# A change to a kernel

A Trainium2 kernel in raw Bass. Each change is traced through the code before it is run; then its result is given, and at the end why.

## The inputs

From the reference program:

~~~python
D_MODEL = 1024
BATCH = 1
SEQ = 256
DEPTH = 2
GLA_HEADS = 4
GLA_DK = 64
GLA_DV = 128
GLA_RANK = 16
GLA_TAU = 16.0
GLA_CHUNK = 64
DIFF_HEADS = 4
DIFF_DH = 64
DIFF_DV = 2 * DIFF_DH
Q_BLOCK = 128
A_QK = GLA_HEADS * GLA_DK
A_V = GLA_HEADS * GLA_DV
B_QK = DIFF_HEADS * 2 * DIFF_DH
B_V = DIFF_HEADS * DIFF_DV
EVEN_IN = 2 * A_QK + 2 * A_V + GLA_RANK + 2 * B_QK + B_V
EVEN_MIX = A_V + B_V
DIL_PATTERNS = ((128, 1), (512, 4), (2048, 16))
DIL_GROUPS = 3
DIL_HEADS = 4
DIL_DH = 128
ODD_IN = DIL_GROUPS * 3 * DIL_HEADS * DIL_DH
ODD_MIX = DIL_HEADS * DIL_DH
D_FF = 2816
CONV_W = 3
EPS = 1e-6
N_EVEN = (DEPTH + 1) // 2
N_ODD = DEPTH // 2
POOL_WINDOWS = (2, 4, 8, 16)
N_POOL_GROUPS = len(POOL_WINDOWS)
POOL_GROUP_DIM = D_MODEL // 8
POOL_DIM = N_POOL_GROUPS * POOL_GROUP_DIM
N_HEADS = D_MODEL // 128
QK_NOPE = 64
QK_ROPE = 32
V_DIM = 64
Q_LORA = 384
KV_LORA = 256
ROPE_THETA = 10000.0
ATTN_DIM = N_HEADS * V_DIM
D_FF_2 = 4 * D_MODEL
N_MOD = 6
def setup_inputs(seed=0):
    out = dict(first_inputs(seed))
    for name, value in second_inputs(seed + 1).items():
        if name != "x":
            out[name + "_2"] = value
    return out
def setup_inputs(seed=0):
    import zlib
    import numpy as np
    out = dict(_drawn_inputs(seed))
    spreads = {}
    factors = {'norm_ffn': 3.012,
     'ev_b_a': 3.027,
     'ev_gla_gain': 6.297,
     'ev_dq_gain': 4.661,
     'ev_dk_gain': 5.014,
     'ev_lq1': 6.112,
     'ev_lk1': 8.0,
     'ev_diff_gain': 4.82,
     'od_q_gain': 8.0,
     'od_k_gain': 8.0,
     'ffn_conv_b': 6.172,
     'ln1_g_2': 8.0,
     'ln2_g_2': 6.445,
     'b_ada_2': 3.816,
     'q_norm_g_2': 8.0,
     'w_uq_2': 2.796,
     'kv_norm_g_2': 8.0,
     'w_uk_2': 3.297,
     'pool_scale_2': 8.0,
     'final_g_2': 7.891,
     'ev_lq2': 5.002,
     'ev_lk2': 8.0}
    for name, (base, spread) in spreads.items():
        noise = np.random.default_rng([zlib.crc32(name.encode()), seed]).standard_normal(out[name].shape)
        drawn = base * np.exp(spread * noise) if base else spread * noise
        out[name] = __import__('jax').numpy.asarray(drawn.astype(out[name].dtype))
    for name, factor in factors.items():
        out[name] = (out[name] * factor).astype(out[name].dtype)
    return out
~~~

## The kernel

This version passes the check below. Parts that the changes do not touch are left out, as marked.

~~~python
import itertools
from contextlib import ExitStack
import numpy as np
import concourse.bass as bass
from concourse import mybir
P = 128
TOK = 256
D = 1024
KB = D // P
FF1, FF2 = 2816, 4096
EPS = 1e-6
F32 = mybir.dt.float32
# ... lines 13 to 18 left out
RAW, SPLIT, RELU = 3, 3, 3
# ... lines 20 to 22 left out
CHUNK = 2048
NEG = -1e30
EXP_LN, EXP_TANH = "natural_log_exp_and_others", "exp_and_others"
# ... lines 26 to 38 stand in the diff
    def cols(a, n):
        return list(range(a, a + n))
# ... lines 41 to 43 left out
    for name, base, tm in (("bq0", o["bq"], 0), ("ar", o["ar"], 0), ("bk0", o["bk"], 0), ("bv0", o["bv"], 1), ("bq1", o["bq"] + 256, 0),
# ... lines 45 to 49 left out
    def out_proj(tag, src, op="O"):
# ... lines 51 to 99 left out
    at, bank = 0, {}
# ... lines 101 to 167 left out
def build(nc, xT, stream, ada, cond, consts_d, params_d, positions, out):
    CH, _ = linear_chunks()
    BY = {x["name"]: x for x in CH}
# ... lines 171 to 173 left out
    with ctx:
        def sb(name, shape, dt=F32, stack=ctx):
            return stack.enter_context(nc.sbuf_tensor(name, shape, dt))
        def sem(name):
            return ctx.enter_context(nc.semaphore(name))
        consts = sb("consts", [P, sizes["consts"]])
        params = sb("params", [P, sizes["params"]])
        def col(name, a=0, n=None):
            kind, at, size = where[name]
# ... lines 183 to 188 left out
        low = [sb(f"low{i}", [P, CHUNK], F32R) for i in range(SPLIT)]
# ... lines 190 to 193 left out
        small = sb("small", [P, 64])
# ... lines 195 to 199 left out
        rn = sb("rn", [P, TOK])
# ... lines 201 to 226 left out
        W = [f(f"W{i}", [P, TOK]) for i in range(2)]
# ... lines 228 to 236 left out
        sb("below", [P, TOP_WORDS], F32, top)
        crow = sb("crow", [P, D], F32, top)
        top.close()
        adaln = ExitStack()
        adaw = [sb(f"adaw{i}", [P, 2, D], F32, adaln) for i in range(3)]
        third = ExitStack()
        sb("below_third", [P, 11264], F32, third)
# ... lines 244 to 249 stand in the diff
        AL = f("act_low", [P, 22, TOK], F32R)
        cg = [f(f"gate{i}", [P, 2, TOK]) for i in range(2)]
        cv = [f(f"val{i}", [P, 2, TOK]) for i in range(2)]
        ffn.close()
        odd = ExitStack()
        f = lambda n, s, d=F32: sb(n, s, d, odd)
# ... lines 256 to 258 left out
        DS = [f(f"DS{i}", [P, 3 * TOK]) for i in range(2)]
# ... lines 260 to 282 left out
        za = f("za", [P, KB, TOK])
        zb = f("zb", [P, KB, TOK])
        MS = [f(f"MS{i}", [P, TOK]) for i in range(2)]
# ... lines 286 to 290 left out
        BH = f("act2_high", [P, 32, TOK], F32R)
        BL = f("act2_low", [P, 32, TOK], F32R)
        rl = [f(f"relu{i}", [P, 2, TOK]) for i in range(RELU)]
        adax = [f(f"adax{i}", [P, 2, D]) for i in range(2)]
        ffn2.close()
        ps = [ctx.enter_context(nc.psum_tensor(f"bank{i}", [P, 2, TOK], F32)) for i in range(8)]
# ... lines 297 to 311 left out
        S = {n: sem(n) for n in names}
# ... lines 313 to 317 left out
            FILLS[name] = total
            total += pairs
# ... lines 320 to 330 stand in the diff
            if i == 3:
# ... lines 332 to 336 left out
        def gain_and_shift(i):
            if i == 8:
                return col("final_g"), None
            if i < 4:
                return col("norm_mix" if i % 2 == 0 else "norm_ffn", 8 * (i // 2), 8), None
            l, which = (i - 4) // 2, i % 2
            return gmod[:, l, which, :], mod[:, l, 24 * which:24 * which + 8]
        DIFF_U, GLA_U, DIFF_QK = (4, 5), (6, 7), (1, 3)
        UNIT_SUMS, KV_AT = {6: TB, 8: TB}, (SB0, SB1, TB)
        UNIT_AT = {4: OB, 5: OB, 6: SB0, 7: SB1}
        MIX_ORDER = (4, 5, 6, 7, 0, 1, 2, 3)
# ... lines 348 to 354 left out
        def st_(name, i=0):
            order.append((name, i))
# ... lines 357 to 363 left out
                st_(kind, u)
# ... lines 365 to 371 stand in the diff
                        st_("high", name)
                else:
                    c(name, split=not held)
                if pair > behind:
                    st_("sumsq", (i, behind))
# ... lines 377 to 383 stand in the diff
                    st_("low_half", ("odo1", n - 2))
                if held:
# ... lines 386 to 395 stand in the diff
            st_("xg", (0, p))
# ... lines 397 to 399 left out
        c("bq0"), c("ar"), st_("ar")
# ... lines 401 to 489 left out
        for l in range(2):
# ... lines 491 to 495 left out
            pair = [((l, 2 * n), (l, 2 * n + 1)) for n in range(8)]
# ... lines 497 to 528 left out
            at = itertools.count(16)
# ... lines 530 to 535 left out
        for stage, i in order:
            if stage == "chunk":
                done = BY[i]["n"]
# ... lines 539 to 542 left out
        def bank_of(ch, i=0):
            return ch["bank"][i]
# ... lines 545 to 551 stand in the diff
                return S["ar_copied"], 1
            if name in units:
# ... lines 554 to 608 left out
        def _(sp):
# ... lines 610 to 612 left out
            for ch in CH:
                n, w = ch["n"], ch["width"]
                if n == RAW:
# ... lines 616 to 619 left out
                    sp.dma_start(posi[:], positions.to_broadcast([P, TOK])).then_inc(S["pos_in"], 16)
# ... lines 621 to 637 left out
        def _(pe):
# ... lines 639 to 643 left out
                    pe.wait_ge(*free_after.pop(b))
            HIGH_OF = {S["operand_low"]: S["operand_high"], S["cq_low"]: S["cq_high"], S["ckv_low"]: S["ckv_high"],
# ... lines 646 to 652 stand in the diff
                    return S["operand_low"], lambda k: FILLS["mix0"] + MIX_ORDER.index(k) // 2 + 1
                if name in ("up0v0", "up1g0"):
                    return S["operand_low"], lambda k: FILLS["n1" if name[2] == "0" else "n3"] + k // 2 + 1
                if name == "od001":
                    return S["operand_low"], lambda k: FILLS["n2"] + k // 2 + 1
                if name == "odo0":
                    return S["operand_low"], lambda k: FILLS["mix1"] + k // 2 + 1
# ... lines 660 to 666 stand in the diff
                    return S["cq_low"], lambda k: int(name[3]) + 1
                if name.startswith("uk"):
# ... lines 669 to 671 left out
                if name.startswith("pp") and name.endswith("0"):
                    return S["y_low"], lambda k: 2 * int(name[2]) + k // 2 + 1
                if name.startswith("pa") and name.endswith("_0"):
# ... lines 675 to 681 stand in the diff
                return None
            def chunk(name):
                ch = BY[name]
                n, rows, width = ch["n"], ch["rows"], ch["width"]
                wh, wl = high[n % SPLIT], low[n % SPLIT]
                act = "A" if ch["op"] == "A" and name[0] == "d" else "B" if ch["op"] == "A" else ch["op"]
# ... lines 688 to 694 stand in the diff
                if n:
                    pe.wait_ge(S["low_ready"], n + 1)
                else:
                    pe.wait_ge(S["first_low"], 1)
                if ch["first"]:
                    for i in range(ch["banks"]):
                        claim(bank_of(ch, i))
# ... lines 702 to 706 left out
                def need(k):
                    nonlocal seen
                    if waits is not None and waits[1](k) > seen:
# ... lines 710 to 726 stand in the diff
                        if at == 0 and name in BEHIND_NORM:
                            pe.wait_ge(S["first_high"], BEHIND_NORM.index(name) + 1)
                        else:
                            pe.wait_ge(HIGH_OF[waits[0]], waits[1](some[-1]))
                        for k in some:
# ... lines 732 to 748 stand in the diff
                    for t in range(2):
                        for i, k in enumerate(rows):
                            need(k)
                            o = (ps[bank_of(ch)][:, t, :] if ncols == 256 else
                                 ps[bank_of(ch, t)][:].rearrange("p a b -> p (a b)"))
                            w = slice(i * ncols, (i + 1) * ncols)
                            tk = slice(t * P, (t + 1) * P)
                            pe.matmul(o, ol[:, k, tk], wh[:, w], start=i == 0, stop=False)
                            pe.matmul(o, oh[:, k, tk], wl[:, w], start=False, stop=False)
                            mm = pe.matmul(o, oh[:, k, tk], wh[:, w], start=False, stop=i == len(rows) - 1)
                elif waits is not None and waits[0] in HIGH_OF and not ch["diag"]:
                    mm = high_part_first(MIX_ORDER if ch["op"] == "M" else list(rows))
                else:
                    blocks = range(len(parts))
                    turns = MIX_ORDER if ch["op"] == "M" else rows
# ... lines 764 to 771 left out
                    for i, k, b in steps:
# ... lines 773 to 775 left out
                        one = ch["first"] and (ch["diag"] or k == turns[0]) and (ch["apart"] or b % 2 == 0)
# ... lines 777 to 779 left out
                        mm = pe.matmul(o, wh[:, w], oh[:, k, :], start=False, stop=end, skip_group_check=True)
                        if ch["halves"] and end and b == 0:
                            mm.then_inc(S["half_done"], 1)
                        if name.startswith("pa") and end and b == 1:
                            mm.then_inc(S["merge_half"], 1)
                mm.then_inc(S["products_done"], 1)
# ... lines 786 to 788 left out
            def sumsq(a):
# ... lines 790 to 794 left out
                if i == 0:
                    pe.wait_ge(S["ones_in"], 16)
                    for pair in range(4):
                        pe.wait_ge(S["squares_paired"], pair + 1)
                        mm = pe.matmul(total, col("ones"), h[:, 2 * pair, :], start=pair == 0, stop=pair == 3)
                    mm.then_inc(S["sumsq_ready"], 1)
# ... lines 801 to 832 left out
            def la_(_):
# ... lines 834 to 836 left out
                for b in range(2):
                    mm = pe.matmul(ps[TB][:, b, :], col("w_a2", b * P, P)[0:16], ar[:], start=True, stop=True)
                mm.then_inc(S["la_done"], 1)
                free_after[TB] = (S["la_biased"], 1)
            def ket(_):
                pe.wait_ge(S["gla_k"], 1)
                claim(TB)
                for t in range(2):
                    for b in range(2):
                        mm = pe.transpose(ps[TB][:, t, b * P:(b + 1) * P], la[:, b, t * P:(t + 1) * P], col("ident"))
                mm.then_inc(S["ket_done"], 1)
                free_after[TB] = (S["ket_copied"], 1)
            def gla_att(_):
                claim(SB0)
                claim(SB1)
                for b in range(2):
                    for t in range(2):
                        tk = slice(t * P, (t + 1) * P)
                        for half in range(2):
                            r = slice(64 * half, 64 * half + 64)
                            mm = pe.matmul(ps[(SB0, SB1)[half]][:, b, tk], kd[r, b, tk], qd[r, b, tk],
# ... lines 858 to 862 left out
            def gla_kv(_):
                pe.wait_ge(S["ket_copied"], 1)
                pe.wait_ge(S["va_ready"], 2)
                for some in ((0, 1), (2,)):
                    for cc in some:
                        claim(KV_AT[cc])
                    for b in range(2):
                        for half in range(2):
                            for cc in some:
# ... lines 872 to 874 left out
                                mm = pe.matmul(ps[KV_AT[cc]][64 * half:64 * half + 64, 0, b * P:(b + 1) * P],
# ... lines 876 to 981 left out
            def dil_p2(_):
                claim(OB)
                for groups in ((0, 1), (2,)):
# ... lines 985 to 988 left out
                    for u in range(4, 8):
# ... lines 990 to 992 left out
                        for g in groups:
                            for kt in range(qt + 1):
                                mm = pe.matmul(ps[OB][:, hh % 2, qt * P:(qt + 1) * P],
# ... lines 996 to 1006 left out
            def wide(a):
# ... lines 1008 to 1011 left out
                blocks = range(3) if which == 0 else range(3, 5)
                for k in blocks:
                    mm = pe.matmul(ps[NB][:, 0, :], col("ones"), za[:, k, :], start=k == blocks[0], stop=k == blocks[-1])
                mm.then_inc(S["wide_sums"], 1)
# ... lines 1016 to 1038 left out
            def mla_t(a):
# ... lines 1040 to 1044 left out
                for kt in range(u % 2 + 1):
                    mm = pe.transpose(ps[TB][:, u % 2, kt * P:(kt + 1) * P], MS[u % 2][:, kt * P:(kt + 1) * P],
                                      col("ident"))
                mm.then_inc(S["mla_turned"], 1)
                if u % 2:
                    free_after[TB] = (S["mla_copied"], U + 1)
            def mla_p(a):
# ... lines 1052 to 1058 left out
                for qt, kt in ((0, 0), (1, 0), (1, 1)):
                    for side in range(2):
                        hh = 2 * m + side
                        mm = pe.matmul(ps[bank][64 * side:64 * side + 64, m % 2, qt * P:(qt + 1) * P],
                                       mv[:, kt, hh * 64:(hh + 1) * 64], MT[2 * side + qt][:, kt * P:(kt + 1) * P],
                                       start=kt == 0, stop=kt == qt)
                mm.then_inc(S["mla_pv"], 1)
# ... lines 1066 to 1076 left out
        def _(act):
            chain, split_to = [0], [0]
            def link(ins):
                chain[0] += 1
                ins.then_inc(S["act_chain"], 1)
                act.wait_ge(S["act_chain"], chain[0])
            def high_upto(n):
                while split_to[0] <= min(n, NCH - 1):
# ... lines 1085 to 1090 left out
                    at = w // 2 if m == 0 else 0
# ... lines 1092 to 1094 left out
            def squares_of(u, src):
                if u >= 2:
                    act.wait_ge(S["unit_sums"], u - 1)
                act.activation(sq[u % 2][:], src, ACT.Square).then_inc(S["unit_squares"], 1)
            def unit(u):
# ... lines 1100 to 1104 left out
                act.activation(rb[u % 2][:], rb[u % 2][:], ACT.Exp, scale=-0.5).then_inc(S["unit_rstd"], 1)
            def chunk(name):
                ch = BY[name]
                n = ch["n"]
                if ch["halves"]:
                    return
# ... lines 1111 to 1117 stand in the diff
                    j = int(name[2]) * 256
                    act.activation(va[:, :, j:j + 256], ps[b][:], ACT.Copy).then_inc(S["va_ready"], 1)
                elif name in units:
                    squares_of(units[name], src[:])
                elif name in ("bv0", "bv1"):
                    j = int(name[2]) * 256
                    act.activation(vb[:, :, j:j + 256], ps[b][:], ACT.Copy).then_inc(S["vb_ready"], 1)
# ... lines 1125 to 1138 left out
                elif name.startswith("od") and name[2] != "o":
                    hp, g, q = (int(v) for v in name[2:])
                    if q == 2:
                        act.activation(dv[hp][g][:], ps[b][:], ACT.Copy).then_inc(S["dv_ready"], 1)
                    else:
# ... lines 1144 to 1150 stand in the diff
                    act.activation(za[:, 3:5, :], ps[b][:], ACT.Square).then_inc(S["wide_squares"], 1)
                elif name[0] == "u" and name[1].isdigit():
                    j = int(name[2])
                    act.activation(up[:, 2 * j:2 * j + 2, PAD:], ps[b][:], ACT.Copy).then_inc(S["u_ready"], 1)
# ... lines 1155 to 1160 left out
                elif name.startswith("uqr"):
                    act.activation(qr[:], ps[b][:], ACT.Copy).then_inc(S["qr_copied"], 1)
# ... lines 1163 to 1170 left out
                elif name.startswith("wp"):
                    l = int(name[2])
                    for g in range(4):
                        ins = act.activation(p1[:, g, PAD:], ps[bank_of(ch, g // 2)][:, g % 2, :], ACT.Copy,
                                             scale=col("pool_scale", 4 * l + g, 1))
                        if g % 2:
                            ins.then_inc(S["y_ready"], 1)
                elif name.startswith("fa"):
# ... lines 1179 to 1185 stand in the diff
                        act.wait_ge(S["merged"], 4 * l + p + 1)
                        act.activation(OH[:, 2 * p:2 * p + 2, :], h[:, 2 * p:2 * p + 2, :], ACT.Copy, scale=0.5)\
                            .then_inc(S["operand_high"], 1)
            def high_after(name):
                if BY[name]["n"] not in BEFORE_NORM.values():
                    high_upto(BY[name]["n"] + SPLIT)
            def first_split(_):
                act.wait_ge(S["first_in"], 16)
                act.activation(high[0][:, 0:CHUNK // 2], raw[0][:, 0:CHUNK // 2], ACT.Copy).then_inc(S["first_half"], 1)
            def times_gain(i, k):
# ... lines 1196 to 1210 stand in the diff
                i, p = a
                if i == 0:
                    act.wait_ge(S[f"x_in{p // 2}"], 16)
# ... lines 1214 to 1229 stand in the diff
                else:
                    act.wait_ge(S["x_updated"], 4 * (i - 1) + p + 1)
                act.activation(h[:, 2 * p:2 * p + 2, :], x[:, 2 * p:2 * p + 2, :], ACT.Square)\
                    .then_inc(S["squares_ready"], 1)
            def norm(i):
# ... lines 1235 to 1239 left out
                act.activation(rn[:], rn[:], ACT.Exp, scale=-0.5).then_inc(S["rstd_ready"], 1)
                if i < 8:
                    _, shift = gain_and_shift(i)
# ... lines 1243 to 1251 left out
                    for p in range(1, 4):
                        act.wait_ge(S["normed"], 4 * i + p + 1)
                        if shift is None:
                            ins = rounded(2 * p, 2)
                        else:
                            rounded(2 * p, 1)
                            ins = rounded(2 * p + 1, 1)
# ... lines 1259 to 1265 stand in the diff
                act.wait_ge(S["late_in"], 32)
            def turns(_):
# ... lines 1268 to 1271 left out
            def lam(_):
                act.wait_ge(S["lam_sums"], 1)
                act.activation(small[:, 4:6], small[:, 2:4], ACT.Exp).then_inc(S["lam_exp"], 1)
            def ar_(_):
                act.activation(ar[:], ps[OB][0:16, 0, :], ACT.Copy).then_inc(S["ar_copied"], 1)
# ... lines 1277 to 1285 left out
            def la_exps(_):
                act.wait_ge(S["la_diff"], 1)
                act.activation(eb[:], bc[:], ACT.Exp, scale=1 / 16).then_inc(S["gate_exps"], 1)
                act.activation(enb[:], bc[:], ACT.Exp, scale=-1 / 16).then_inc(S["gate_exps"], 1)
                act.activation(ebl[:], ebl[:], ACT.Exp, scale=1 / 16).then_inc(S["gate_exps"], 1)
            def ket(_):
                act.wait_ge(S["ket_done"], 1)
                act.activation(keT[:], ps[TB][:], ACT.Copy).then_inc(S["ket_copied"], 1)
# ... lines 1294 to 1307 left out
            def softmax_exp(scores, sums, src, neg_max, total, scale, inc):
                act.wait_ge(*scores)
                act.activation(src, src, ACT.Exp, bias=neg_max, scale=scale, accum_out=total).then_inc(inc, 1)
# ... lines 1311 to 1317 left out
            def diff_t(u):
# ... lines 1319 to 1322 left out
                act.activation(WT[u % 4][:, 0:nk], ps[TB][:, u % 2, 0:nk], ACT.Copy).then_inc(S["diff_copied"], 1)
# ... lines 1324 to 1328 left out
            def dil_t(a):
# ... lines 1330 to 1334 left out
                act.activation(DT[hh % 3][qt][:, 3 * part:3 * part + 3, :], ps[TB][:].rearrange("p a b -> p (a b)")[:, 0:384]
                               .rearrange("p (a b) -> p a b", a=3), ACT.Copy).then_inc(S["dil_copied"], 1)
            def dil_o(hp):
                act.wait_ge(S["dil_pv"], hp + 4)
                act.activation(YH[:, 2 * hp:2 * hp + 2, :], ps[OB][:], ACT.Copy).then_inc(S["operand_high"], 1)
            def ada_cond(_):
                act.dma_start(crow[:], cond.to_broadcast([P, D])).then_inc(S["c_in"], 16)
# ... lines 1342 to 1356 left out
            def act_(a):
                l, j = a
                act.wait_ge(S["act_mul"], 11 * l + j + 1)
                act.activation(AH[:, 2 * j:2 * j + 2, :], cg[j % 2][:], ACT.Copy).then_inc(S["act_high"], 1)
                if j == 10:
                    act.preload_act_table_set(EXP_LN)
            def act2(a):
                l, p = a
                act.wait_ge(S["sq_done"], 16 * l + p + 1)
                act.activation(BH[:, 2 * p:2 * p + 2, :], rl[p % RELU][:], ACT.Copy).then_inc(S["act2_high"], 1)
            def kr_(l):
                act.activation(kr[:], ps[bank_of(BY[f"cq{l}b"], 1)][0:32, 0, :], ACT.Copy).then_inc(S["kr_copied"], 1)
# ... lines 1369 to 1401 left out
            def mla_t(a):
# ... lines 1403 to 1407 left out
                act.activation(MT[u % 4][:, 0:nk], ps[TB][:, u % 2, 0:nk], ACT.Copy).then_inc(S["mla_copied"], 1)
            def mla_p(a):
                l, m = a
                if m % 2:
                    i = m // 2
                    act.wait_ge(S["mla_pv"], 4 * l + m + 1)
                    act.activation(SCH[:, 2 * i:2 * i + 2, :], ps[MLA_OUT[i]][:], ACT.Copy).then_inc(S["att_high"], 1)
# ... lines 1415 to 1423 left out
            stages = dict(chunk=chunk, high=high_after, first_split=first_split, xg=xg, square=square, norm=norm, late=late, dil_o=dil_o, mla_p=mla_p, unit=unit,
                          turns=turns, lam=lam, ar=ar_, la=la_, la_exps=la_exps, ket=ket,
# ... lines 1426 to 1433 left out
        def _(dve):
            chain, split_to = [0], [0]
            def link(ins):
                chain[0] += 1
                ins.then_inc(S["dve_chain"], 1)
                dve.wait_ge(S["dve_chain"], chain[0])
            def low_upto(n):
                while split_to[0] <= min(n, NCH - 1):
# ... lines 1442 to 1446 left out
                    at = w // 2 if m == 0 else 0
                    dve.tensor_tensor(low[m % SPLIT][:, at:w], raw[m % RAW][:, at:w], high[m % SPLIT][:, at:w],
                                      ALU.subtract).then_inc(S["low_ready"], 1)
# ... lines 1450 to 1486 left out
            def xg(a):
                i, p = a
                if i == 0:
# ... lines 1490 to 1493 left out
                    g, _ = gain_and_shift(0)
# ... lines 1495 to 1506 stand in the diff
                for i, k in enumerate((6, 7)):
# ... lines 1508 to 1512 left out
                    o = ps[bank_of(ch, i)][:, 0, :]
# ... lines 1514 to 1537 left out
            def chunk(name):
                ch = BY[name]
                n, b = ch["n"], bank_of(ch)
                if ch["halves"]:
                    halves_to_x(ch)
                    return
                src = first_out if name in FIRST else ps[b]
# ... lines 1545 to 1552 stand in the diff
                    dve.wait_ge(S["products_done"], n + 1)
                if name == "aq":
# ... lines 1555 to 1620 left out
            def norm(i):
                dve.wait_ge(S["rstd_ready"], i + 1)
                if i == 8:
                    for p in range(4):
                        dve.wait_ge(*xg_landed(i, p))
                        dve.tensor_tensor(h[:, 2 * p:2 * p + 2, :], XG[p][:], rn[:].rearrange("p (a b) -> p a b", a=1)
                                          .to_broadcast([P, 2, TOK]), ALU.mult).then_inc(S["normed"], 1)
                    return
                _, shift = gain_and_shift(i)
# ... lines 1630 to 1632 left out
                def pair(p):
# ... lines 1634 to 1639 left out
                def low_of(p):
                    dve.wait_ge(S["operand_high"], FILLS[f"n{i}"] + p + 1)
                    if shift is None:
                        ins = dve.tensor_tensor(OL[:, 2 * p:2 * p + 2, :], XG[p][:, 0:2, :], OH[:, 2 * p:2 * p + 2, :],
                                                ALU.subtract)
                    else:
                        for k in (2 * p, 2 * p + 1):
                            ins = dve.scalar_tensor_tensor(out=OL[:, k, :], in0=XG[p][:, k % 2, :], scalar=shift[:, k:k + 1],
                                                           in1=OH[:, k, :], op0=ALU.add, op1=ALU.subtract)
                    ins.then_inc(S["operand_low"], 1)
                pair(0), pair(1), low_of(0), pair(2), low_of(1)
# ... lines 1651 to 1657 stand in the diff
            def lam(_):
                dve.wait_ge(S["params_in"], 16)
# ... lines 1660 to 1662 left out
                dve.reduce_sum(small[:, 2:4], lt, AX.X).then_inc(S["lam_sums"], 1)
# ... lines 1664 to 1667 left out
            def la_(_):
# ... lines 1669 to 1678 left out
                dve.tensor_tensor(ebl[:].rearrange("p b (c t) -> p (b c) t", c=4), b4[:, :, 63:64].to_broadcast([P, 8, 64]),
                                  b4, ALU.subtract).then_inc(S["la_diff"], 1)
            def unit(u):
# ... lines 1682 to 1684 left out
                if u < 4:
                    hp, k = u // 2, u % 2
                    src = ps[bank_of(BY[("bq0", "bk0", "bq1", "bk1")[u]])]
# ... lines 1688 to 1695 left out
                else:
                    hp, g, k = (u - 8) // 6, (u - 8) % 6 // 2, u % 2
                    src = ps[bank_of(BY[f"od{hp}{g}{k}"])] if u > 8 else first_out
# ... lines 1699 to 1727 left out
            def mix(a):
                p, i = a
                dve.wait_ge(S["operand_high"], FILLS["mix0"] + i + 1)
                dve.tensor_tensor(XL[:, 2 * p:2 * p + 2, :], h[:, 2 * p:2 * p + 2, :], XH[:, 2 * p:2 * p + 2, :],
                                  ALU.subtract).then_inc(S["operand_low"], 1)
# ... lines 1733 to 1810 left out
            def wide(a):
                l, which = a
                i = 2 * l + which
# ... lines 1814 to 1820 stand in the diff
                    dve.wait_ge(S["cq_high"], l + 1)
                    dve.tensor_tensor(SQL[:, 0:3, :], zb[:, 0:3, :], SQH[:, 0:3, :], ALU.subtract)\
                        .then_inc(S["cq_low"], 1)
                else:
                    for k in range(2):
                        ins = dve.scalar_tensor_tensor(out=zb[:, 3 + k, :], in0=ps[bank_of(BY[f"ckv{l}"])][:, k, :],
# ... lines 1827 to 1849 left out
            def y_(l):
                for i in range(2):
                    dve.wait_ge(S["y_high"], 2 * l + i + 1)
                    dve.tensor_tensor(SQL[:, 2 * i:2 * i + 2, :], p1[:, 2 * i:2 * i + 2, PAD:],
                                      SQH[:, 2 * i:2 * i + 2, :], ALU.subtract).then_inc(S["y_low"], 1)
# ... lines 1855 to 1887 left out
        def _(pool):
            chain = [0]
            def link(ins):
                chain[0] += 1
                ins.then_inc(S["pool_chain"], 1)
                pool.wait_ge(S["pool_chain"], chain[0])
            def trig(_):
                magic = 12582912.0
                turns = cosT
# ... lines 1897 to 1935 left out
            def krot(l):
                pool.wait_ge(S["krope_done"], l + 1)
                zero_pads(l)
                src = kr[:].rearrange("p (a b) -> p a b", a=1).to_broadcast([32, 8, TOK])
# ... lines 1940 to 1979 left out
    one = np.float32(1.0)
# ... lines 1981 to 2000 left out
        _, at, n = where[name]
# ... lines 2002 to 2009 left out
    def put(name, v, at=0):
        _, c0, n = where[name]
        a[:v.shape[0], c0 + at:c0 + at + v.shape[1]] = v
    put("b_a", by_feature(np.asarray(i["ev_b_a"]).reshape(-1)[HEADS_IN_HALVES]))
    for name, src in (("norm_mix", "norm_mix"), ("norm_ffn", "norm_ffn"),
                      ("gla_gain", "ev_gla_gain"), ("diff_gain", "ev_diff_gain"), ("od_q_gain", "od_q_gain"),
                      ("od_k_gain", "od_k_gain"), ("ln1", "ln1_g_2"), ("ln2", "ln2_g_2"), ("b_ada", "b_ada_2"),
                      ("q_norm", "q_norm_g_2"), ("kv_norm", "kv_norm_g_2"), ("pool_scale", "pool_scale_2"),
                      ("final_g", "final_g_2")):
        put(name, by_feature(i[src]))
    for name, src in (("dq_gain", "ev_dq_gain"), ("dk_gain", "ev_dk_gain")):
# ... lines 2021 to 2032 left out
    for ch in chunks:
# ... lines 2034 to 2046 left out
    _, total = linear_chunks()
# ... lines 2048 to 2063 left out
~~~

## The check

Each version is built for the chip and then run in the instruction-level simulator with its race detector on. The run must end, and the outputs must be finite and agree with the reference within bounds. A version can fail by a data race, a semaphore race, a deadlock, NaN or inf, wrong values, a read of memory that it has not written, or a refusal by the build. The simulator fills memory that was never written with NaN and refuses most reads of bytes that still belong to an earlier tile. The race detector takes semaphore waits and drains, with what follows from them, as order. Queue order serves between TensorE's matmuls and transposes, except in the row-tile case below; on another engine it does not order a compute instruction's write after an earlier compute instruction's read, whatever the distance. It also counts as data races, when nothing orders them, two engines on one PSUM bank and 32-partition quadrant, reads included; two matmuls from different row tiles of one tiling mode into one bank and quadrant; and two Pool instructions in which different Q7 cores both read or both write the same 16 partitions, the cores being counted from each operand's start partition. A wait on an engine's compute instruction covers its earlier compute instructions. Most reads of SBUF or PSUM bytes last written under another tensor's name are refused, padding included.

## Change 1, to the kernel above

~~~diff
--- before.py
+++ after.py
@@ -26,13 +26,15 @@
 TWO_PI_PARTS = (6.28125, 0.0019302368164062500, 0.0000050703630862)
 HALVES = ["evo3", "odo3"] + [f"{tag}_3_{i}" for tag, n in (("down0", 3), ("down1", 3), ("fb0", 4), ("fb1", 4))
                              for i in range(n)] + ["wo0_3", "wo1_3"]
+FIRST = {'up0g0': 1, 'od000': 2, 'cq0a': 4, 'fa0_0': 5, 'fa1_0': 7}
+SHIFTED = ('cq0a', 'fa0_0', 'fa1_0')
 def linear_chunks():
     c = []
     def add(name, src, rows, cols, first=True, last=True, tm=False, diag=False, op="O"):
         ncols = len(cols)
         nb = max(1, ncols // 256) if not diag else 2
         halves = name in HALVES
-        apart = halves or ncols == 160
+        apart = halves or ncols == 160 or name in SHIFTED
         c.append(dict(name=name, src=src, rows=list(rows), cols=cols, first=first, last=last, tm=tm,
                       diag=diag, op=op, banks=2 if apart else nb, apart=apart, halves=halves and last,
                       width=ncols * (1 if diag else len(rows))))
@@ -244,6 +246,11 @@
         GH2 = sb("third_high", [P, KB, TOK], F32R, third)
         GL2 = sb("third_low", [P, KB, TOK], F32R, third)
         third.close()
+        fifth = ExitStack()
+        sb("below_fifth", [P, 11264], F32, fifth)
+        GH4 = sb("fifth_high", [P, KB, TOK + 2], F32R, fifth)
+        GL4 = sb("fifth_low", [P, KB, TOK + 2], F32R, fifth)
+        fifth.close()
         ffn = ExitStack()
         f = lambda n, s, d=F32: sb(n, s, d, ffn)
         AH = f("act_high", [P, 22, TOK], F32R)
@@ -320,11 +327,20 @@
         order = []
         units = {"bq0": 0, "bk0": 1, "bq1": 2, "bk1": 3}
         MLA_OUT = (OB, NB)
-        FIRST = {"up0g0": 1, "od000": 2}
-        GAIN_HIGH = (None, AH[:, 13:21, :], GH2)
-        GAIN_LOW = (None, AL[:, 13:21, :], GL2)
+        RANK = {i: n + 1 for n, i in enumerate(FIRST.values())}
+        def in_tail(t):
+            return t[:].rearrange("p a b -> p (a b)")[:, 22 * TOK:22 * TOK + KB * (TOK + 2)]\
+                .rearrange("p (a b) -> p a b", a=KB)
+        GAIN_HIGH = {1: AH[:, 13:21, :], 2: GH2, 3: AH[:, 13:21, :], 4: GH4, 5: in_tail(BH), 7: in_tail(BH)}
+        GAIN_LOW = {1: AL[:, 13:21, :], 2: GL2, 3: AL[:, 13:21, :], 4: GL4, 5: in_tail(BL), 7: in_tail(BL)}
+        def gain_high(i, k):
+            return GAIN_HIGH[i][k // 4][:, k % 4, :] if i == 6 else GAIN_HIGH[i][:, k, :]
+        def gain_low(i, k):
+            return GAIN_LOW[i][k // 4][:, k % 4, :] if i == 6 else GAIN_LOW[i][:, k, :]
+        def shift_columns(tiles, i, k):
+            return (tiles[i][k // 4] if i == 6 else tiles[i])[:, :, TOK:TOK + 2]
         first_out = h[:, 0:2, :]
-        BEHIND_NORM = ("bq0", "up0v0", "od001", "up1g0", "cq0a", "fa0_0", "cq1a", "fa1_0")
+        BEHIND_NORM = ('bq0', 'up0v0', 'od001', 'up1g0', 'cq0b', 'fa0_1', 'cq1a', 'fa1_1')
         def xg_landed(i, p):
             if i == 0 and p >= 2:
                 return S["xg_pool"], p - 1
@@ -365,7 +381,7 @@
         def projection(names, i, after=None):
             pair = behind = 0
             for n, name in enumerate(names):
-                held = name in ("down0_3_1",)
+                held = name in ('down0_3_1', 'down1_3_1')
                 if i == 3 and n:
                     c(name, split=False)
                     if n < 3:
@@ -377,7 +393,7 @@
                     behind += 1
                 if BY[name]["last"]:
                     st_("square", (i, pair)), st_("square_add", (i, pair))
-                    if i == 3 or pair < 3 or i in (1, 2):
+                    if pair < 3 or i in RANK:
                         st_("xg", (i, pair))
                     pair += 1
                 if i == 3 and n >= 2:
@@ -386,10 +402,10 @@
                     st_("high", name)
                 if after is not None:
                     after()
-            if i >= 3:
+            if i not in RANK:
                 st_("sumsq", (i, 3))
-            if i == 2:
-                st_("low", "down0_3_1")
+            if i in (2, 4):
+                st_("low", f"down{(i - 2) // 2}_3_1")
         for p in range(4):
             st_("square", (0, p)), st_("square_add", (0, p))
         for p in range(4):
@@ -545,7 +561,7 @@
         def freed_by(ch, i):
             name = ch["name"]
             if name in FIRST:
-                return S["first_scaled"], FIRST[name]
+                return S["first_scaled"], RANK[FIRST[name]]
             if name in ("av0", "av1"):
                 return S["va_ready"], int(name[2]) + 1
             if name == "ar":
@@ -646,7 +662,7 @@
                        S["y_low"]: S["y_high"], S["att_low"]: S["att_high"], S["gain_low"]: S["gain_high"]}
             def operand_wait(name):
                 if name in FIRST:
-                    return S["gain_low"], lambda k: 4 * (FIRST[name] - 1) + k // 2 + 1
+                    return S["gain_low"], lambda k: 4 * (RANK[FIRST[name]] - 1) + k // 2 + 1
                 if name == "bq0":
                     return S["operand_low"], lambda k: FILLS["n0"] + k // 2 + 1
                 if name == "evo0":
@@ -660,7 +676,7 @@
                 if name.startswith("down") and name.split("_")[1] == "0":
                     l = int(name[4])
                     return S["act_low"], lambda k: 11 * l + k // 2 + 1
-                if name.startswith("cq") and name.endswith("a"):
+                if name in ('cq0b', 'cq1a'):
                     l = int(name[2])
                     return S["operand_low"], lambda k: FILLS[f"n{4 + 2 * l}"] + k // 2 + 1
                 if name.startswith("uqr"):
@@ -675,7 +691,7 @@
                     return S["att_low"], lambda k: 2 * int(name[2]) + k // 2 + 1
                 if name.startswith("wo") and name.endswith("_0"):
                     return S["operand_low"], lambda k: FILLS[f"merged{name[2]}"] + k // 2 + 1
-                if name.startswith("fa") and name.endswith("_0"):
+                if name in ('fa0_1', 'fa1_1'):
                     return S["operand_low"], lambda k: FILLS[f"n{5 + 2 * int(name[2])}"] + k // 2 + 1
                 if name.startswith("fb") and name.split("_")[1] == "0":
                     return S["act2_low"], lambda k: 16 * int(name[2]) + k // 2 + 1
@@ -688,7 +704,7 @@
                 oh, ol = {"O": (OH, OL), "A": (AH, AL), "B": (BH, BL), "Q": (SQH, SQL), "C": (SCH, SCL),
                           "M": (XH, XL), "D": (YH, YL)}[act]
                 if name in FIRST:
-                    oh, ol = GAIN_HIGH[FIRST[name]], GAIN_LOW[FIRST[name]]
+                    oh = ol = None
                 waits, seen = operand_wait(name), 0
                 ncols = len(ch["cols"])
                 parts = [(c0, min(P, ncols - c0)) for c0 in range(0, ncols, P)]
@@ -710,17 +726,19 @@
                         seen = waits[1](k)
                         pe.wait_ge(waits[0], seen)
                 def out_of(b):
+                    if name in SHIFTED:
+                        return ps[bank_of(ch, b)][:].rearrange("p a b -> p (a b)")[:, 0:TOK + 2]
                     if ch["apart"]:
                         return ps[bank_of(ch, b)][0:parts[b][1], 0, :]
                     return ps[bank_of(ch, b // 2)][0:parts[b][1], b % 2, :]
                 def high_part_first(turns):
-                    blocks = range(ncols // P)
-                    if name in BEHIND_NORM and name not in ("up0v0", "od001"):
+                    blocks = range(len(parts))
+                    if name in BEHIND_NORM and BEHIND_NORM.index(name) not in RANK:
                         for _ in range(BUSY):
                             pe.matmul(out_of(0), wh[:, 0:P], wl[:, 0:TOK], start=True, stop=True)
                     for at in range(0, len(turns), 2):
                         some = turns[at:at + 2]
-                        if name in FIRST and at == len(turns) // 2:
+                        if name in FIRST and at == (2 if FIRST[name] > 2 else 4):
                             sumsq((FIRST[name], 3))
                         if n == 0 and at == len(turns) // 2:
                             pe.wait_ge(S["low_ready"], 1)
@@ -732,17 +750,19 @@
                             if k == turns[1] and name in BEHIND_NORM:
                                 pe.wait_ge(HIGH_OF[waits[0]], waits[1](k))
                             for b in blocks:
-                                o = ps[bank_of(ch, b // 2)][:, b % 2, :]
-                                w = slice((k - rows[0]) * ncols + b * P, (k - rows[0]) * ncols + (b + 1) * P)
-                                one = k == turns[0] and b % 2 == 0
-                                pe.matmul(o, wl[:, w], oh[:, k, :], start=one, stop=False, skip_group_check=True)
-                                pe.matmul(o, wh[:, w], oh[:, k, :], start=False, stop=False, skip_group_check=True)
+                                o = out_of(b)
+                                w = slice((k - rows[0]) * ncols + parts[b][0], (k - rows[0]) * ncols + sum(parts[b]))
+                                one = k == turns[0] and (ch["apart"] or b % 2 == 0)
+                                xh = gain_high(FIRST[name], k) if name in FIRST else oh[:, k, :]
+                                pe.matmul(o, wl[:, w], xh, start=one, stop=False, skip_group_check=True)
+                                pe.matmul(o, wh[:, w], xh, start=False, stop=False, skip_group_check=True)
                         pe.wait_ge(waits[0], waits[1](some[-1]))
                         for k in some:
                             for b in blocks:
-                                o = ps[bank_of(ch, b // 2)][:, b % 2, :]
-                                w = slice((k - rows[0]) * ncols + b * P, (k - rows[0]) * ncols + (b + 1) * P)
-                                mm = pe.matmul(o, wh[:, w], ol[:, k, :], start=False, stop=k == turns[-1],
+                                o = out_of(b)
+                                w = slice((k - rows[0]) * ncols + parts[b][0], (k - rows[0]) * ncols + sum(parts[b]))
+                                xl = gain_low(FIRST[name], k) if name in FIRST else ol[:, k, :]
+                                mm = pe.matmul(o, wh[:, w], xl, start=False, stop=k == turns[-1],
                                                skip_group_check=True)
                     return mm
                 if ch["tm"]:
@@ -1111,7 +1131,7 @@
                 b = bank_of(ch)
                 src = first_out if name in FIRST else ps[b]
                 if name in FIRST:
-                    act.wait_ge(S["first_scaled"], FIRST[name])
+                    act.wait_ge(S["first_scaled"], RANK[FIRST[name]])
                 elif not (name.startswith("pa") and name.endswith("1")):
                     act.wait_ge(S["products_done"], n + 1)
                 if name in ("av0", "av1"):
@@ -1144,7 +1164,7 @@
                         squares_of(8 + 6 * hp + 2 * g + q, src[:])
                 elif name.startswith("cq"):
                     if name[3] == "a":
-                        act.activation(za[:, 0:2, :], ps[b][:], ACT.Square)
+                        act.activation(za[:, 0:2, :], src[:], ACT.Square)
                     else:
                         act.activation(za[:, 2, :], ps[b][:, 0, :], ACT.Square).then_inc(S["wide_squares"], 1)
                 elif name.startswith("ckv"):
@@ -1179,7 +1199,7 @@
                     l, p = int(name[2]), int(name.split("_")[1])
                     if p >= RELU:
                         act.wait_ge(S["act2_low"], 16 * l + p - RELU + 1)
-                    act.activation(rl[p % RELU][:], ps[b][:], ACT.Relu).then_inc(S["relu_done"], 1)
+                    act.activation(rl[p % RELU][:], src[:], ACT.Relu).then_inc(S["relu_done"], 1)
                 elif name.startswith("pa"):
                     l, i2 = int(name[2]), int(name[-1])
                     for p in (2 * i2, 2 * i2 + 1):
@@ -1196,15 +1216,21 @@
                 g, _ = gain_and_shift(i)
                 return act.activation(XG[k // 2][:, k % 2, :], x[:, k, :], ACT.Copy, scale=g[:, k:k + 1])
             def high_of_gain(i, k):
-                g, _ = gain_and_shift(i)
-                return act.activation(GAIN_HIGH[i][:, k, :], x[:, k, :], ACT.Copy, scale=g[:, k:k + 1])
+                g, shift = gain_and_shift(i)
+                if shift is not None and k in ((0, 4) if i == 6 else (0,)):
+                    n = 4 if i == 6 else KB
+                    act.activation(shift_columns(GAIN_HIGH, i, k), shift[:, k:k + n].rearrange("p (a b) -> p a b", b=1)
+                                   .to_broadcast([P, n, 2]), ACT.Copy)
+                return act.activation(gain_high(i, k)[:, 0:TOK], x[:, k, :], ACT.Copy, scale=g[:, k:k + 1])
             def xg(a):
                 i, p = a
-                if i in (0, 3) or p == 3:
+                if i == 0 or p == 3:
                     return
-                if i < 3:
+                if i in RANK:
                     high_of_gain(i, 2 * p)
                     high_of_gain(i, 2 * p + 1).then_inc(S["gain_high"], 1)
+                if i == 3:
+                    return
                 times_gain(i, 2 * p)
                 times_gain(i, 2 * p + 1).then_inc(S["xg_ready"], 1)
             def square(a):
@@ -1214,16 +1240,17 @@
                 elif p == 3:
                     act.wait_ge(S["x_half"], i)
                     act.activation(h[:, 6, :], x[:, 6, :], ACT.Square).then_inc(S["square_half"], 1)
-                    if i < 3:
+                    if i in RANK:
                         high_of_gain(i, 6)
-                    elif i > 3:
+                    elif i != 3:
                         times_gain(i, 6)
                     act.wait_ge(S["x_updated"], 4 * i)
                     act.activation(h[:, 7, :], x[:, 7, :], ACT.Square).then_inc(S["squares_ready"], 1)
+                    if i in RANK:
+                        high_of_gain(i, 7).then_inc(S["gain_high"], 1)
                     if i == 3:
                         return
-                    if i < 3:
-                        high_of_gain(i, 7).then_inc(S["gain_high"], 1)
+                    if i in RANK:
                         times_gain(i, 6)
                     times_gain(i, 7).then_inc(S["xg_ready"], 1)
                     return
@@ -1259,7 +1286,7 @@
                         ins.then_inc(S["operand_high"], 1)
                         if p == 1 and i == 0:
                             high_upto(0)
-                        elif p == 1 and i < 3:
+                        elif p == 1 and i in RANK:
                             high_upto(BEFORE_NORM[i] + SPLIT)
                 high_upto(SPLIT - 1 if i == 0 else BEFORE_NORM[i] + SPLIT)
             def late(_):
@@ -1495,12 +1522,17 @@
                     for k in (2 * p, 2 * p + 1):
                         ins = dve.tensor_scalar(XG[p][:, k % 2, :], x[:, k, :], g[:, k:k + 1], None, ALU.mult)
                     ins.then_inc(S["xg_ready"], 1)
-                elif i < 3:
-                    dve.wait_ge(S["gain_high"], 4 * (i - 1) + p + 1)
-                    g, _ = gain_and_shift(i)
+                elif i in RANK:
+                    dve.wait_ge(S["gain_high"], 4 * (RANK[i] - 1) + p + 1)
+                    g, shift = gain_and_shift(i)
+                    if shift is not None and p in ((0, 2) if i == 6 else (0,)):
+                        n = 4 if i == 6 else KB
+                        dve.tensor_tensor(shift_columns(GAIN_LOW, i, 2 * p), shift[:, 2 * p:2 * p + n]
+                                          .rearrange("p (a b) -> p a b", b=1).to_broadcast([P, n, 2]),
+                                          shift_columns(GAIN_HIGH, i, 2 * p), ALU.subtract)
                     for k in (2 * p, 2 * p + 1):
-                        ins = dve.scalar_tensor_tensor(out=GAIN_LOW[i][:, k, :], in0=x[:, k, :], scalar=g[:, k:k + 1],
-                                                       in1=GAIN_HIGH[i][:, k, :], op0=ALU.mult, op1=ALU.subtract)
+                        ins = dve.scalar_tensor_tensor(out=gain_low(i, k)[:, 0:TOK], in0=x[:, k, :], scalar=g[:, k:k + 1],
+                                                       in1=gain_high(i, k)[:, 0:TOK], op0=ALU.mult, op1=ALU.subtract)
                     ins.then_inc(S["gain_low"], 1)
             def halves_to_x(ch):
                 name = ch["name"]
@@ -1545,8 +1577,18 @@
                 if name in FIRST:
                     low_upto(n + SPLIT - 1)
                     dve.wait_ge(S["products_done"], n + 1)
-                    dve.tensor_tensor(first_out, ps[b][:], rn[:].rearrange("p (a b) -> p a b", a=1)
-                                      .to_broadcast([P, 2, TOK]), ALU.mult).then_inc(S["first_scaled"], 1)
+                    if name in SHIFTED:
+                        outs = [ps[bank_of(ch, k)][:].rearrange("p a b -> p (a b)") for k in range(2)]
+                        for k in range(2):
+                            dve.tensor_copy(small[:, 8 + k:9 + k], outs[k][:, TOK:TOK + 1])
+                            ins = dve.tensor_tensor(first_out[:, k, :], outs[k][:, 0:TOK], rn[:], ALU.mult)
+                        link(ins)
+                        for k in range(2):
+                            ins = dve.tensor_scalar(first_out[:, k, :], first_out[:, k, :], small[:, 8 + k:9 + k], None, ALU.add)
+                        ins.then_inc(S["first_scaled"], 1)
+                    else:
+                        dve.tensor_tensor(first_out, ps[b][:], rn[:].rearrange("p (a b) -> p a b", a=1)
+                                          .to_broadcast([P, 2, TOK]), ALU.mult).then_inc(S["first_scaled"], 1)
                 elif name.startswith("pa") and name.endswith("1"):
                     dve.wait_ge(S["merge_half"], int(name[2]) + 1)
                 elif ch["last"] and name.startswith(("aq", "ak", "evo", "odo", "down", "up", "uk", "pp", "pa", "wo", "fb")):
@@ -1651,7 +1693,7 @@
                 if i == 0:
                     low_upto(0)
                 pair(3), low_of(2), low_of(3)
-                if i not in (1, 2):
+                if i not in RANK:
                     low_upto(SPLIT - 1 if i == 0 else BEFORE_NORM[i] + SPLIT)
             def late(_):
                 dve.wait_ge(S["late_in"], 32)
@@ -1814,7 +1856,8 @@
                 dve.wait_ge(S["wide_rstd"], i + 1)
                 if which == 0:
                     for k in range(3):
-                        o = ps[bank_of(BY[f"cq{l}a"])][:, k, :] if k < 2 else ps[bank_of(BY[f"cq{l}b"])][:, 0, :]
+                        o = (ps[bank_of(BY[f"cq{l}b"])][:, 0, :] if k == 2 else first_out[:, k, :]
+                             if f"cq{l}a" in FIRST else ps[bank_of(BY[f"cq{l}a"])][:, k, :])
                         ins = dve.scalar_tensor_tensor(out=zb[:, k, :], in0=o, scalar=col("q_norm", 3 * l + k, 1),
                                                        in1=rn[:], op0=ALU.mult, op1=ALU.mult)
                     ins.then_inc(S["wide_normed"], 1)
~~~

### Trace

1. Hunks in order.
- Constants: `FIRST` gains `cq0a`, `fa0_0`, `fa1_0`; `SHIFTED` gives them `apart`, so two banks each.
- `fifth_high`/`fifth_low`: new tiles, [P, 8, 258], after 11264 words.
- `RANK` numbers the FIRST norms; `GAIN_HIGH`/`GAIN_LOW` become dicts; helpers `in_tail`, `gain_high`, `gain_low`, `shift_columns`; `BEHIND_NORM` renamed entries.
- `projection`: `held` adds `down1_3_1`; the condition that emits `xg` stages changes; the `sumsq` and `low` stages go by `RANK` and `(2, 4)`.
- `freed_by`, `operand_wait`: counts by `RANK`; `cq0b`, `fa0_1`, `fa1_1` now wait on `operand_low`.
- PE `chunk`: gain operands, 258-column outputs, general block widths, place of `sumsq`.
- ACT: `chunk` reads `src`; `high_of_gain` writes shift columns; `xg`, `square`, `norm` conditions change.
- DVE: `xg` low parts and shift columns; `chunk` scales and adds the shift through `small[:, 8:10]`; `norm` and `wide` change.

2. Ranks. `FIRST.values()` is 1, 2, 4, 5, 7, so `RANK` is {1:1, 2:2, 4:3, 5:4, 7:5}. The waits on `gain_low` for `cq0a` are 4*(3-1)+k//2+1: 9 for k=0, 12 for k=7. ACT raises `gain_high` at each pair: p=0..2 in `xg`, p=3 in `square` through `high_of_gain(i, 7)`. DVE raises `gain_low` once for each `xg` stage, so it needs four stages per RANK norm. `if pair < 3 or i in RANK` emits all four for 1, 2, 4, 5 and 7. These counts agree.

3. Same line for norms outside `RANK`. The old line was `if i == 3 or pair < 3 or i in (1, 2)`. For i=3 it emitted pairs 0, 1, 2 and 3. The new line gives for i=3: pair 0, 1, 2 yes; pair 3: `3 < 3` false, `3 in RANK` false. So stage `("xg", (3, 3))` disappears. For i=6 and i=8 it was absent before as well, and ACT makes pair 3 inside `square`. Who makes XG pair 3 for norm 3?

4. ACT as maker. `xg`: `if i == 0 or p == 3: return`, then `if i == 3: return` before `times_gain`. `square` at p=3: `elif i != 3: times_gain(i, 6)` is skipped, and `if i == 3: return` stands before `times_gain(i, 7)`. ACT therefore writes no XG for norm 3, as in the version before. DVE `xg` acts for `i == 0` and `elif i in RANK`, so nothing for 3 either. That leaves Pool, which has `xg_pool`: `xg_landed` names it for i=0, p>=2, and has its own branch `if i == 3:`. Pool's `xg` body is left out, but the ACT and DVE bodies make a stage (3, p) useless to any other engine, and the old condition named i=3 for all four pairs.

5. Who needs it? up1g0 is not in `FIRST`; it sits at `BEHIND_NORM[3]` and waits `operand_low` at `FILLS["n3"] + k // 2 + 1`. DVE `norm(3)` calls `pair(0), pair(1), low_of(0), pair(2), low_of(1)`, then `pair(3), low_of(2), low_of(3)`. The shown i=8 branch waits `dve.wait_ge(*xg_landed(i, p))` for each pair; `pair`'s body is left out, but `low_of(3)` reads `XG[3]`. With Pool making only three pairs, the count for p=3 stays one short. DVE stops there, `normed` never reaches 4*3+4, ACT stops in its loop `act.wait_ge(S["normed"], 4 * i + p + 1)` at p=3, and PE waits in up1g0. Could another printed line emit the stage? The other emission is `st_("xg", (0, p))`, only for norm 0. The after-loop lines add `sumsq` and `low` only. Nothing printed restores it.

6. Remaining places. Splits at i=4: cq0a is the chunk after the last of down1, n0+1 say. `low_upto` for it must come before DVE's `norm(4)`, since `sumsq((4, 3))` runs within cq0a. The `low` stage of `down1_3_0` supplies it, on the reading that this stage splits SPLIT=3 ahead of n0-2; `st_("low", "down1_3_1")` then reaches n0+2, cq0b.

7. PE shapes. cq0a: output `[:, 0:TOK + 2]` is 258 fp32, 1032 bytes, inside one 2 KiB bank as the Trainium skill's PSUM page requires, and `one` is true for each of two banks at `turns[0]`, so neither start clears the other group. cq0b: parts (0,128) and (128,32), slices 0..128 and 128..160, separate banks. This closes.

8. Aliased space. `in_tail` takes flat 5632..7696 of 8192. Blocks 22 to 30 of BH are rewritten by `act2` at p=11 and on, after `sq_done` for those, which follows products PE issues after fa0_0. `fifth_high` covers words from 11264, over `gate` and `val`; its first write follows `x_updated` from a full down1 block, which consumed every `act_low`. What else lies in its last 32 words is left out.

9. DVE scaling. `small[:, 8 + k]` is copied from PSUM, `link(ins)` waits on the later `tensor_tensor`, which covers the copies and the writes to `first_out`, so `tensor_scalar` reads settled values. The Trainium skill's VectorE page reports stale scalar reads between two consecutive DVE ops with no semaphore between them, and the check takes a wait or a drain as order here. Each two-input operation has one PSUM input at most. The algebra is rn·Wᵀ(gx) + Wᵀshift, as wanted. Other users of `small` columns 8 and 9 are not printed.

10. Weighing. The numerics and buffers of the new FIRST chunks hold as printed. The lost stage (3, 3) is met earlier than any of them, at the second feed-forward norm, and on every schedule. It rests on Pool making XG for norm 3 from that stage, which the unseen body does not show but which elimination leaves as the only maker. The forecast is a hang: DVE waits for the fourth XG pair of norm 3, with ACT and PE behind it.

Verdict before the run: it deadlocks (chance of passing: 17 in 100).

### Result

The version deadlocked.

~~~text
DeadlockException: Deadlock detected!
simulate(): machine quiescent with 41 timeline(s) still parked — deadlock:
  core 0 I-13021: parked on SemWait { wait: SyncWait { sync_type: semaphore, id: 144, ant_name: Some("normed"), wait_mode: sem_ge_imm, wait_value: Some(16), wait_reg: None }, receive_overhead_ns: 8 }
  core 0 I-15445: parked on SemWait { wait: SyncWait { sync_type: semaphore, id: 135, ant_name: Some("xg_pool"), wait_mode: sem_ge_imm, wait_value: Some(6), wait_reg: None }, receive_overhead_ns: 7 }
  core 0 I-17092: parked on SemWait { wait: SyncWait { sync_type: semaphore, id: 181, ant_name: Some("silu_done"), wait_mode: sem_ge_imm, wait_value: Some(12), wait_reg: None }, receive_overhead_ns: 8 }
  core 0 I-212: parked on SemWait { wait: SyncWait { sync_type: semaphore, id: 115, ant_name: Some("low_ready"), wait_mode: sem_ge_imm, wait_value: Some(75), wait_reg: None }, receive_overhead_ns: 0 }
  core 0 I-4502: parked on SemWait { wait: SyncWait { sync_type: semaphore, id: 146, ant_name: Some("operand_low"), wait_mode: sem_ge_imm, wait_value: Some(21), wait_reg: None }, receive_overhead_ns: 29 }
[cut]
~~~

## Trying a fix

Steps 3 to 5 found this fault. The message's xg_pool wait for 6 is two increments from norm 0 plus four from norm 3; without stage (3, 3) likely only 5 arrive. The normed wait for 16 is norm 3's fourth pair, 4 * 3 + 3 + 1. The condition must name norm 3 again.

~~~diff
--- before.py
+++ after.py
@@ -394,5 +394,5 @@
                 if BY[name]["last"]:
                     st_("square", (i, pair)), st_("square_add", (i, pair))
-                    if pair < 3 or i in RANK:
+                    if i == 3 or pair < 3 or i in RANK:
                         st_("xg", (i, pair))
                     pair += 1
~~~

The stage (3, 3) returns, so Pool can make the fourth pair and xg_pool reaches 6; DVE, ACT and PE then move on. ACT returns at p == 3 and DVE has no branch for norm 3, so no other count moves. The risk is a second fault that the hang hid in the new first chunks of norms 4, 5 and 7: stale names in the last words of fifth_high, the split order, or a race on small columns 8 and 9. Chance of passing: 66 in 100.

The patched version passed the check.

The run confirms that the restored stage `("xg", (3, 3))` ends the hang; the patched version was not run on a chip. The patch cures the fault and gives up nothing of the change. That Pool makes this pair, and so the "only 5", rests on its left-out body. "The condition must name norm 3 again" is too strong: a separate `st_("xg", (3, 3))` after the `square_add` stage of pair 3, the fourth pair, would emit the same stage.

## Why change 1 failed

The rule is the code's own semaphore count: each pair that a norm waits for needs a stage that makes it. Before the change, `i == 3 or` in the condition kept that stage for norm 3, which had no place among the first chunks. The Trainium skill's page on debugging hangs names unsatisfiable waits as a cause of hangs, so a chip would likely hang too (not run).

The trace in hindsight. The forecast was right. Step 3 decided it, with step 5 following the lost stage to DVE, ACT and PE.

Step 8 is false in "its last 32 words". `fifth_high` has 8*258 = 2064 words, and the two `gate` and two `val` tiles have 4*512 = 2048, so 16 words lie beyond them; all of `fifth_low` lies beyond too.

Step 4 reached Pool by elimination, since its `xg` body is left out; the wait on `xg_pool` in the message supports that. Step 6 guessed at what the `low` stage splits, and step 8 left the bytes behind `val` open. The patched version keeps these lines and passed, so the simulator accepted them.

To carry over. When a condition that emits stages for several engines is rewritten around a new table, list every index the old condition named and check, per engine, whose semaphore increments hang on each dropped stage.
